# A change to a kernel

A Trainium2 kernel in Tile. Each change is traced through the code before it is run; then its result is given, and at the end why.

## The inputs

From the reference program:

~~~python
D_MODEL = 1024
BATCH = 1
SEQ = 512
DEPTH = 2
DEC_BATCH = 1
DEC_SEQ = 512
PAST_LEN = 128
N_MIXERS = 2
EXPAND = 2
D_INNER = EXPAND * D_MODEL
N_HEADS = 8
DA_HEAD_DIM = D_INNER // (2 * N_HEADS)
DA_V_DIM = 2 * DA_HEAD_DIM
DA_QK_WIDTH = 2 * N_HEADS * DA_HEAD_DIM
DA_IN = 2 * DA_QK_WIDTH + 2 * D_INNER
ROPE_THETA = 10000.0
Q_BLOCK = 128
RET_QK_DIM = D_MODEL // N_HEADS
RET_V_DIM = D_INNER // N_HEADS
RET_QK_WIDTH = N_HEADS * RET_QK_DIM
RET_IN = 2 * RET_QK_WIDTH + 2 * D_INNER
RET_CHUNK = 128
RET_ROT_BASE = 10000.0
N_ATTN_LAYERS = (DEPTH + 1) // 2
N_RET_LAYERS = DEPTH // 2
NORM_EPS = 1e-6
SUBLN_EPS = 1e-5
kernel_name = "diffattn_retnet_bidir_encoder"
_drawn_inputs = setup_inputs
def setup_inputs(seed: int = 0) -> dict:
    key = jax.random.key(seed)
    ks = jax.random.split(key, 16)
    f32 = jnp.float32
    base_decay = jnp.log(-jnp.log1p(-(2.0 ** (-5.0 - jnp.arange(N_HEADS, dtype=f32)))))
    return {
        "x_prompt": jax.random.normal(ks[0], (BATCH, SEQ, D_MODEL), f32),
        "x_sample": jax.random.normal(ks[1], (DEC_BATCH, DEC_SEQ, D_MODEL), f32),
        "norm_g": 1.0 + 0.02 * jax.random.normal(ks[2], (DEPTH, D_MODEL), f32),
        "da_w_in": jax.random.normal(ks[3], (N_ATTN_LAYERS, D_MODEL, DA_IN), f32) * D_MODEL ** -0.5,
        "da_lambda_q1": 0.1 * jax.random.normal(ks[4], (N_ATTN_LAYERS, DA_HEAD_DIM), f32),
        "da_lambda_k1": 0.1 * jax.random.normal(ks[5], (N_ATTN_LAYERS, DA_HEAD_DIM), f32),
        "da_lambda_q2": 0.1 * jax.random.normal(ks[6], (N_ATTN_LAYERS, DA_HEAD_DIM), f32),
        "da_lambda_k2": 0.1 * jax.random.normal(ks[7], (N_ATTN_LAYERS, DA_HEAD_DIM), f32),
        "da_subln_g": 1.0 + 0.02 * jax.random.normal(ks[8], (N_ATTN_LAYERS, DA_V_DIM), f32),
        "da_w_out": jax.random.normal(ks[9], (N_ATTN_LAYERS, D_INNER, D_MODEL), f32) * D_INNER ** -0.5,
        "ret_w_in": jax.random.normal(ks[10], (N_RET_LAYERS, D_MODEL, RET_IN), f32) * D_MODEL ** -0.5,
        "ret_decay_fwd": base_decay[None] + 0.1 * jax.random.normal(ks[11], (N_RET_LAYERS, N_HEADS), f32),
        "ret_decay_bwd": base_decay[None] + 0.1 * jax.random.normal(ks[12], (N_RET_LAYERS, N_HEADS), f32),
        "ret_subln_g": 1.0 + 0.02 * jax.random.normal(ks[13], (N_RET_LAYERS, RET_V_DIM), f32),
        "ret_w_out": jax.random.normal(ks[14], (N_RET_LAYERS, D_INNER, D_MODEL), f32) * D_INNER ** -0.5,
        "final_norm_g": 1.0 + 0.02 * jax.random.normal(ks[15], (D_MODEL,), f32),
    }
def setup_inputs(seed=0):
    import zlib
    import numpy as np
    out = dict(_drawn_inputs(seed))
    spreads = {}
    factors = {'da_lambda_q1': 6.61, 'da_subln_g': 5.263, 'ret_subln_g': 5.626, 'final_norm_g': 2.862}
    for name, (base, spread) in spreads.items():
        noise = np.random.default_rng([zlib.crc32(name.encode()), seed]).standard_normal(out[name].shape)
        drawn = base * np.exp(spread * noise) if base else spread * noise
        out[name] = __import__('jax').numpy.asarray(drawn.astype(out[name].dtype))
    for name, factor in factors.items():
        out[name] = (out[name] * factor).astype(out[name].dtype)
    return out
~~~

## The kernel

This version passes the check below. Lines that stand in the diff are not repeated here, as marked.

~~~python
# ... lines 1 to 3 stand in the diff
import concourse.tile as tile
from concourse import mybir
from concourse._compat import with_exitstack
F32 = mybir.dt.float32
F32R = mybir.dt.float32r
AF = mybir.ActivationFunctionType
ALU = mybir.AluOpType
AX = mybir.AxisListType
P = 128
S = 512
D = 1024
KT = D // P
NT = S // P
NH = 8
NG = 2
DI = 2048
SC = P ** -0.5
# ... lines 21 to 26 stand in the diff
    ctx: ExitStack,
    tc: tile.TileContext,
    x_prompt, x_sample, norm_g, da_w_in, lq1, lk1, lq2, lk2, da_subln_g, da_w_out,
    ret_w_in, decay_fwd, decay_bwd, ret_subln_g, ret_w_out, final_norm_g,
    rope_tab, rot_tab, ident_in, dist_in,
    y_prompt, y_sample,
):
    nc = tc.nc
    xs = (x_prompt, x_sample)
# ... lines 36 to 42 stand in the diff
        cnt[0] += 1
        return f"{s}_{cnt[0]}"
    def raw_t(shape):
        return wk.tile(shape, F32, tag="raw", name=nm("raw"), bufs=3)
    def ws_t(shape):
        return wk.tile(shape, F32R, tag="ws", name=nm("ws"), bufs=4)
    def pj_t():
        return pj.tile([P, S], F32, tag="pj", name=nm("pj"))
    def tmp_t(dt=F32):
        return wk.tile([P, S], F32, tag="sw", name=nm("sw"), bufs=1)
    def col(n=1, tag="c", bufs=2):
        return wk.tile([P, n], F32, tag=tag, name=nm(tag), bufs=bufs)
    ident = cp.tile([P, P], F32, tag="ident", name="ident")
    nc.sync.dma_start(ident, ident_in)
    rows = wk.tile([P, P], F32, tag="on", name="rows")
# ... lines 58 to 73 stand in the diff
    nc.vector.memset(mhalf, -0.5)
    gps = pj_t()
# ... lines 76 to 90 stand in the diff
            h = hh[:, k % 2, :]
# ... lines 92 to 101 stand in the diff
        m = col(n, tag=f"ms{n}")
        nc.vector.tensor_scalar(m, ss, 1.0 / D, eps, op0=ALU.mult, op1=ALU.add)
        r = col(n, tag=f"rstd{n}")
        nc.gpsimd.tensor_tensor(r, m, mhalf[:, 0:n], op=ALU.pow)
        return r
    def load_x(g):
        out = []
        for t in range(NT):
            xt = cp.tile([P, D], F32, tag=f"qk{4 * g + t}", name=nm("xnat"))
# ... lines 111 to 130 stand in the diff
            r = raw_t([P, 4, P])
            nc.sync.dma_start(
                r, w[half * 512:(half + 1) * 512, c0:c0 + P].rearrange("(k p) c -> p k c", p=P))
            s = ws_t([P, 2, 4, P])
            if deint:
                rv = r.rearrange("p k (i two) -> p k two i", two=2)
                hv = s[:, 0].rearrange("p k (two i) -> p k two i", two=2)
                lo = s[:, 1].rearrange("p k (two i) -> p k two i", two=2)
            else:
                rv, hv, lo = r, s[:, 0], s[:, 1]
            nc.scalar.copy(hv, rv)
# ... lines 142 to 148 stand in the diff
            ps = pj_t()
            for k in range(KT):
                for i, (a, b) in enumerate(PASSES):
                    nc.tensor.matmul(
                        ps, ws[k // 4][:, a, k % 4, :], hT[g][:, b, k, :],
# ... lines 154 to 177 stand in the diff
                r, w[q * 256:(q + 1) * 256, c0:c0 + 256].rearrange("(k p) c -> p k c", p=P))
# ... lines 179 to 202 stand in the diff
    def gate_steps(w, c0, e, sg):
        def ev(g, ps):
            th = junk(S)
            nc.scalar.activation(th, ps, AF.Tanh, scale=0.5)
            nc.vector.scalar_tensor_tensor(
                sg[g][:, e, :], th, 1.0, ps, op0=ALU.add, op1=ALU.mult)
        return proj_steps(w, c0 + e * P, ev)
    def run(gen):
        for _ in gen:
            pass
# ... lines 213 to 309 stand in the diff
    ls = cp.tile([P, 2], F32, tag="ls", name="ls")
    nc.vector.tensor_reduce(ls, lp, op=ALU.add, axis=AX.X)
    nc.scalar.activation(ls, ls, AF.Exp)
    neglam = cp.tile([P, 1], F32, tag="neglam", name="neglam")
    nc.vector.tensor_tensor(neglam, ls[:, 1:2], ls[:, 0:1], op=ALU.subtract)
    nc.vector.tensor_scalar(neglam, neglam, -LAMBDA_INIT, None, op0=ALU.add)
    lr = cp.tile([P, 2, NH], F32, tag="lr", name="lr")
    nc.scalar.activation(lr, dec, AF.Exp)
# ... lines 318 to 441 stand in the diff
        mid2 = wk.tile([P, P], F32, tag="on", name=nm("mid2"), bufs=2)
        nc.vector.tensor_scalar(mid, Fd[:, 384:512], 0.0, lr[:, 0, h:h + 1], op0=ALU.max, op1=ALU.mult)
        nc.vector.tensor_scalar(mid2, Fd[:, 384:512], 0.0, lr[:, 1, h:h + 1], op0=ALU.min, op1=ALU.mult)
        nc.vector.tensor_tensor(mid, mid, mid2, op=ALU.add)
# ... lines 446 to 452 stand in the diff
        aTs = {}
        for g in range(NG):
            for j in range(NT):
                s = sc.tile([P, S], F32, tag="sc", name=nm("s2"), bufs=2)
                for i, (a, b) in enumerate(PASSES):
# ... lines 458 to 465 stand in the diff
                nc.vector.tensor_tensor(aT[:, 1, :], t1, aT[:, 0, :].bitcast(F32), op=ALU.subtract)
                aTs[g, j] = aT
                step(fill[g], 2)
# ... lines 469 to 479 stand in the diff
        ons = {}
# ... lines 481 to 507 stand in the diff
_OUTS = [((1, S, D), 'float32'), ((1, S, D), 'float32')]
def _tables():
    import numpy as np
    pos = np.arange(S, dtype=np.float32)[:, None]
    def tab(inv):
        ang = (pos * inv[None, :].astype(np.float32)).astype(np.float32).astype(np.float64)
        c = np.cos(ang).astype(np.float32).T
        s = np.sin(ang).astype(np.float32).T
        return np.ascontiguousarray(np.stack([np.concatenate([c, c]), np.concatenate([s, -s])]))
    half = P // 2
    inv1 = (10000.0 ** (-np.arange(0, P, 2, dtype=np.float64) / P)).astype(np.float32)
    lin = (np.arange(half, dtype=np.float32) / np.float32(half - 1)).astype(np.float64)
    inv2 = np.float32(1.0) / (10000.0 ** lin).astype(np.float32)
    dist = np.arange(896, dtype=np.float32)[None, :] - 384.0 - np.arange(P, dtype=np.float32)[:, None]
    return [("rope", tab(inv1)), ("rot", tab(inv2)), ("ident", np.eye(P, dtype=np.float32)),
            ("dist", np.ascontiguousarray(dist.astype(np.float32)))]
def kernel(**inputs):
    import numpy as _np
    import concourse.bacc as _bacc
    import concourse.tile as _tile
    from concourse import mybir as _mybir
    from concourse.bass_utils import run_bass_kernel_spmd as _run
    nc = _bacc.Bacc("TRN2", target_bir_lowering=False, num_devices=1, dynamic_dma_scratch_size=1024)
    arrays, args = {}, []
    named = [(n, _np.ascontiguousarray(_np.asarray(inputs[n]))) for n in _INS] + _tables()
    for name, a in named:
        arrays[f"in_{name}_dram"] = a
        args.append(nc.dram_tensor(f"in_{name}_dram", a.shape, _mybir.dt.from_np(a.dtype), kind="ExternalInput").ap())
    for i, (shape, dtype) in enumerate(_OUTS):
        dt = _mybir.dt.from_np(_np.dtype(dtype))
        args.append(nc.dram_tensor(f"out_{i}_dram", shape, dt, kind="ExternalOutput").ap())
    with _tile.TileContext(nc) as tc:
        trunk_kernel(tc, *args)
    r = _run(nc, [arrays], core_ids=[0])
    got = tuple(r.results[0][f"out_{i}_dram"] for i in range(len(_OUTS)))
    return got
~~~

## The check

Each version is built for the chip and then run in the instruction-level simulator with its race detector on. The run must end, and the outputs must be finite and agree with the reference within bounds. A version can fail by a data race, a semaphore race, a deadlock, NaN or inf, wrong values, a read of memory that it has not written, or a refusal by the build. The simulator fills memory that was never written with NaN and refuses most reads of bytes that still belong to an earlier tile. Tile gives a tile its slot at its first write; tiles of one tag take their slots in the order in which the code first writes them, while other ready work may be reordered; a deadlock over slots is found when the kernel is built.

## Change 1, to the kernel above

~~~diff
--- before.py
+++ after.py
@@ -1,3 +1,4 @@
+import itertools
 import math
 from contextlib import ExitStack
 import concourse.bass as bass
@@ -21,6 +22,11 @@
 EPS = 1e-6
 SUB_EPS = 1e-5
 LAMBDA_INIT = 0.8 - 0.6 * math.exp(-0.3 * 0)
+MAN = [mybir.EngineType.PE, mybir.EngineType.DVE, mybir.EngineType.Activation]
+FILL = [(2, 2, 0, 0), (0, 2, 0, 0), (0, 1, 0, 0), (0, 2, 0, 0), (0, 1, 0, 0), (0, 2, 0, 1), (0, 1, 0, 1),
+        (0, 2, 0, 0), (2, 2, 0, 0), (4, 0, 1, 0)]
+FILL_LAST = [(0, 3, 0, 0), (0, 2, 0, 0), (0, 1, 0, 0), (0, 1, 0, 0), (0, 1, 0, 1), (0, 0, 0, 1), (0, 1, 0, 1),
+             (0, 1, 0, 1), (1, 1, 1, 0), (0, 2, 0, 0)]
 PASSES = ((0, 0), (0, 1), (1, 0))
 @with_exitstack
 def trunk_kernel(
@@ -36,7 +42,7 @@
     ys = (y_prompt, y_sample)
     cp = ctx.enter_context(tc.tile_pool(name="cp", bufs=1))
     wk = ctx.enter_context(tc.tile_pool(name="wk", bufs=2))
-    pj = ctx.enter_context(tc.tile_pool(name="pj", bufs=4, space=bass.MemoryType.PSUM))
+    pj = ctx.enter_context(tc.tile_pool(name="pj", bufs=3, space=bass.MemoryType.PSUM))
     sc = ctx.enter_context(tc.tile_pool(name="sc", bufs=1, space=bass.MemoryType.PSUM))
     cnt = [0]
     def nm(s):
@@ -58,16 +64,6 @@
     nc.scalar.dma_start(rows[0:16, :], norm_g.rearrange("l (k p) -> (l k) p", p=P))
     nc.scalar.dma_start(rows[16:18, :], da_subln_g.rearrange("l (k p) -> (l k) p", p=P))
     nc.scalar.dma_start(rows[18:20, :], ret_subln_g.rearrange("l (k p) -> (l k) p", p=P))
-    cos = cp.tile([P, S], F32, tag="cos", name="cos1")
-    sin = cp.tile([P, S], F32, tag="sin", name="sin1")
-    nc.scalar.dma_start(cos, rope_tab[0])
-    nc.scalar.dma_start(sin, rope_tab[1])
-    lv = wk.tile([P, 4, P], F32, tag="sw", name="lv", bufs=1)
-    for i, l in enumerate((lq1, lk1, lq2, lk2)):
-        nc.scalar.dma_start(lv[:, i, :], l[0:1, :].partition_broadcast(P))
-    dec = cp.tile([P, 2, NH], F32, tag="dec", name="dec")
-    nc.scalar.dma_start(dec[:, 0, :], decay_fwd[0:1, :].partition_broadcast(P))
-    nc.scalar.dma_start(dec[:, 1, :], decay_bwd[0:1, :].partition_broadcast(P))
     ones = cp.tile([P, P], F32, tag="ones", name="ones")
     nc.vector.memset(ones, 1.0)
     mhalf = cp.tile([P, NT], F32, tag="mhalf", name="mhalf")
@@ -76,15 +72,18 @@
     nc.tensor.transpose(gps[:, 0:20], rows[0:20, :], ident[0:20, 0:20])
     gcol = cp.tile([P, 20], F32, tag="gcol", name="gcol")
     nc.vector.tensor_copy(gcol[:, 0:16], gps[:, 0:16])
-    nc.vector.tensor_scalar(gcol[:, 16:18], gps[:, 16:18], 0.5 * (1.0 - LAMBDA_INIT), None, op0=ALU.mult)
-    nc.vector.tensor_scalar(gcol[:, 18:20], gps[:, 18:20], 0.5, None, op0=ALU.mult)
+    nc.vector.tensor_scalar(gcol[:, 16:18], gps[:, 16:18], 8.0 * (1.0 - LAMBDA_INIT), None, op0=ALU.mult)
+    nc.vector.tensor_scalar(gcol[:, 18:20], gps[:, 18:20], 8.0, None, op0=ALU.mult)
+    hT = {}
+    tabs = {}
     xT = [cp.tile([P, KT, S], F32, tag=f"xT{g}", name=f"xT{g}") for g in range(NG)]
     def bcast_col(R, t, c):
         dg = wk.tile([P, P], F32, tag="on", name=nm("dg"), bufs=2)
         nc.vector.tensor_scalar(dg, ident, c, None, op0=ALU.mult)
         nc.tensor.matmul(R[:, t * P:(t + 1) * P], ones, dg, start=True, stop=True)
-    def make_h(g, layer, R):
-        hT = cp.tile([P, 2, KT, S], F32R, tag=f"hT{g}", name=nm(f"hT{g}"))
+    def normalise(g, layer, R):
+        new_h(g)
+        hg = hT[g]
         for k in range(KT):
             if k % 2 == 0:
                 hh = cp.tile([P, 2, S], F32, tag=f"p{k // 2 % 2}", name=nm("h"))
@@ -92,10 +91,11 @@
             nc.vector.scalar_tensor_tensor(
                 h, xT[g][:, k, :], gcol[:, layer * KT + k:layer * KT + k + 1], R,
                 op0=ALU.mult, op1=ALU.mult)
-            nc.scalar.copy(hT[:, 0, k, :], h)
+            nc.scalar.copy(hg[:, 0, k, :], h)
             eng = nc.gpsimd if k % 2 == 0 else nc.vector
-            eng.tensor_tensor(hT[:, 1, k, :], h, hT[:, 0, k, :].bitcast(F32), op=ALU.subtract)
-        return hT
+            eng.tensor_tensor(hg[:, 1, k, :], h, hg[:, 0, k, :].bitcast(F32), op=ALU.subtract)
+    def new_R():
+        return sc.tile([P, S], F32, tag="sc", name=nm("R"), bufs=2)
     def junk(n):
         return wk.tile([P, n], F32, tag="th", name=nm("junk"), bufs=1)
     def rstd_of(ss, n, eps):
@@ -111,20 +111,27 @@
             nc.sync.dma_start(xt, xs[g][0, t * P:(t + 1) * P, :])
             out.append(xt)
         return out
-    def first_h(g, xnat):
-        R = sc.tile([P, S], F32, tag="sc", name=nm("R"), bufs=2)
-        for t in range(NT):
-            xt = xnat[t]
-            ss = col(1, tag="ssf")
-            jk = cp.tile([P, D], F32, tag="aT0", name=nm("jk"))
-            nc.scalar.activation(jk, xt, AF.Square, accum_out=ss)
-            for i in range(2):
-                ps = sc.tile([P, 4, P], F32, tag=("tp", "o")[i], name=nm("xtp"))
-                for k in range(4):
-                    nc.tensor.transpose(ps[:, k, :], xt[:, (4 * i + k) * P:(4 * i + k + 1) * P], ident)
-                nc.vector.tensor_copy(xT[g][:, 4 * i:4 * i + 4, t * P:(t + 1) * P], ps)
-            bcast_col(R, t, rstd_of(ss, 1, EPS))
-        return make_h(g, 0, R)
+    def load_tab(tab):
+        c = cp.tile([P, S], F32, tag="cos", name=nm("cos"))
+        s = cp.tile([P, S], F32, tag="sin", name=nm("sin"))
+        nc.sync.dma_start(c, tab[0])
+        nc.sync.dma_start(s, tab[1])
+        return c, s
+    def new_h(g):
+        hT[g] = cp.tile([P, 2, KT, S], F32R, tag=f"hT{g}", name=nm(f"hT{g}"))
+    def gain(layer, k):
+        return gcol[:, layer * KT + k:layer * KT + k + 1]
+    def raw_hi(g, layer, k, src):
+        nc.scalar.activation(hT[g][:, 0, k, :], src, AF.Copy, scale=gain(layer, k))
+    def raw_lo(g, layer, k, src):
+        nc.vector.scalar_tensor_tensor(
+            hT[g][:, 1, k, :], src, gain(layer, k), hT[g][:, 0, k, :].bitcast(F32),
+            op0=ALU.mult, op1=ALU.subtract)
+    def scaled_tab(g, R):
+        t = wk.tile([P, 2, S], F32, tag=f"sg{g}", name=nm("tabR"), bufs=1)
+        for i in range(2):
+            nc.vector.tensor_tensor(t[:, i, :], R, tab[i], op=ALU.mult)
+        tabs[g] = t[:, 0, :], t[:, 1, :]
     def load_cols(w, c0, deint=False):
         out = []
         for half in range(2):
@@ -142,7 +149,7 @@
             nc.gpsimd.tensor_tensor(lo, rv, hv.bitcast(F32), op=ALU.subtract)
             out.append(s)
         return out
-    def proj_steps(w, c0, evac, deint=False, piece=6, ws=None):
+    def proj_steps(w, c0, evac, deint=False, piece=3, ws=None, late=None):
         ws = ws or load_cols(w, c0, deint)
         n = 0
         for g in range(NG):
@@ -154,24 +161,30 @@
                         start=(k == 0 and i == 0), stop=(k == KT - 1 and i == 2))
                     n += 1
                     if k == KT - 1 and i == 2:
-                        evac(g, ps)
+                        if late is None:
+                            evac(g, ps)
+                        else:
+                            late[g] = lambda g=g, ps=ps: evac(g, ps)
                     if n % piece == 0:
                         yield
     def proj_T(w, c0, evac, deint=False):
         for _ in proj_steps(w, c0, evac, deint):
             pass
-    def rope(dst, ps):
+    def rope(dst, ps, scaled, g):
+        cos, sin = tabs[g]
         t2 = wk.tile([P, S], F32, tag="sw", name=nm("t2"), bufs=1)
         t1 = wk.tile([P, S], F32, tag="t1", name=nm("t1"), bufs=1)
-        nc.vector.tensor_tensor(t2[0:64, :], ps[64:128, :], sin[64:128, :], op=ALU.mult)
-        nc.vector.tensor_tensor(t2[64:128, :], ps[0:64, :], sin[0:64, :], op=ALU.mult)
-        nc.vector.tensor_tensor(t1, ps, cos, op=ALU.mult)
+        for o, p, tb in ((t2[0:64, :], ps[64:128, :], sin[64:128, :]),
+                         (t2[64:128, :], ps[0:64, :], sin[0:64, :]), (t1, ps, cos)):
+            if scaled:
+                nc.vector.scalar_tensor_tensor(o, p, SC, tb, op0=ALU.mult, op1=ALU.mult)
+            else:
+                nc.vector.tensor_tensor(o, p, tb, op=ALU.mult)
         nc.gpsimd.tensor_tensor(t1, t1, t2, op=ALU.add)
         nc.scalar.copy(dst[:, 0, :], t1)
         nc.gpsimd.tensor_tensor(dst[:, 1, :], t1, dst[:, 0, :].bitcast(F32), op=ALU.subtract)
-    def proj_v(w, c0):
-        vt = [wk.tile([P, 2, NT, 256], F32R, tag=f"v{g}", name=nm("v"), bufs=1) for g in range(NG)]
-        pss = [[pj_t() for _ in range(2)] for _ in range(NG)]
+    def v_weights(w, c0):
+        ws = []
         for q in range(4):
             r = raw_t([P, 2, 256])
             nc.sync.dma_start(
@@ -179,24 +192,25 @@
             s = ws_t([P, 2, 2, 256])
             nc.scalar.copy(s[:, 0], r)
             nc.gpsimd.tensor_tensor(s[:, 1], r, s[:, 0].bitcast(F32), op=ALU.subtract)
-            for kl in range(2):
-                k = 2 * q + kl
-                for g in range(NG):
-                    for t in range(NT):
-                        ps = pss[g][t // 2]
-                        for i, (a, b) in enumerate(PASSES):
-                            nc.tensor.matmul(
-                                ps[:, (t % 2) * 256:(t % 2) * 256 + 256],
-                                hT[g][:, b, k, t * P:(t + 1) * P], s[:, a, kl, :],
-                                start=(k == 0 and i == 0 and t % 2 == 0),
-                                stop=(k == KT - 1 and i == 2), skip_group_check=True)
-        for g in range(NG):
-            for u in range(2):
-                ps = pss[g][u].rearrange("p (t e) -> p t e", t=2)
-                nc.scalar.copy(vt[g][:, 0, 2 * u:2 * u + 2, :], ps)
-                nc.vector.tensor_tensor(
-                    vt[g][:, 1, 2 * u:2 * u + 2, :], ps,
-                    vt[g][:, 0, 2 * u:2 * u + 2, :].bitcast(F32), op=ALU.subtract)
+            ws.append(s)
+        return ws
+    def proj_v(ws, g):
+        vt = wk.tile([P, 2, NT, 256], F32R, tag=f"v{g}", name=nm("v"), bufs=1)
+        pss = [pj_t() for _ in range(2)]
+        for k in range(KT):
+            for t in range(NT):
+                for i, (a, b) in enumerate(PASSES):
+                    nc.tensor.matmul(
+                        pss[t // 2][:, (t % 2) * 256:(t % 2) * 256 + 256],
+                        hT[g][:, b, k, t * P:(t + 1) * P], ws[k // 2][:, a, k % 2, :],
+                        start=(k == 0 and i == 0 and t % 2 == 0),
+                        stop=(k == KT - 1 and i == 2), skip_group_check=True)
+        for u in range(2):
+            ps = pss[u].rearrange("p (t e) -> p t e", t=2)
+            nc.scalar.copy(vt[:, 0, 2 * u:2 * u + 2, :], ps)
+            nc.vector.tensor_tensor(
+                vt[:, 1, 2 * u:2 * u + 2, :], ps,
+                vt[:, 0, 2 * u:2 * u + 2, :].bitcast(F32), op=ALU.subtract)
         return vt
     def new_sg():
         return [wk.tile([P, 2, S], F32, tag=f"sg{g}", name=nm("sg"), bufs=1) for g in range(NG)]
@@ -213,97 +227,202 @@
     def step(gen, n=1):
         for _ in range(n):
             next(gen, None)
-    def norm_o(o, scale_col):
+    def norm_stats(o, scale_col=None):
         ss = col(tag="css")
         if scale_col is None:
-            nc.scalar.activation(junk(256), o, AF.Square, accum_out=ss)
+            nc.scalar.activation(junk(256), o[:, 0:256], AF.Square, accum_out=ss)
         else:
-            nc.scalar.activation(junk(256), o, AF.Square, scale=scale_col, accum_out=ss)
+            nc.scalar.activation(junk(256), o[:, 0:256], AF.Square, scale=scale_col, accum_out=ss)
+        nc.gpsimd.tensor_scalar(ss, ss, 256 * SUB_EPS, None, op0=ALU.add)
         rs = col(tag="crs")
-        nc.gpsimd.tensor_scalar(ss, ss, 256 * SUB_EPS, None, op0=ALU.add)
         nc.gpsimd.tensor_tensor(rs, ss, mhalf[:, 0:1], op=ALU.pow)
+        if scale_col is None:
+            return rs
         rr = col(tag="crr")
-        if scale_col is None:
-            nc.vector.tensor_scalar(rr, rs, 16.0, None, op0=ALU.mult)
-        else:
-            nc.vector.tensor_scalar(rr, rs, scale_col, 16.0, op0=ALU.mult, op1=ALU.mult)
+        nc.gpsimd.tensor_tensor(rr, rs, scale_col, op=ALU.mult)
+        return rr
+    def norm_apply(o, rr):
         on = wk.tile([P, 256], F32, tag="on", name=nm("on"), bufs=2)
-        nc.scalar.activation(on, o, AF.Copy, scale=rr)
+        nc.scalar.activation(on, o[:, 0:256], AF.Copy, scale=rr)
         return on
-    def gate_o(on, sg, oT, t):
-        tp = sc.tile([P, S], F32, tag="tp", name=nm("tpo"))
+    def turn_o(o, on):
         for e in range(2):
-            nc.tensor.transpose(tp[:, e * P:(e + 1) * P], on[:, e * P:(e + 1) * P], ident)
+            nc.tensor.transpose(o[:, 256 + e * P:256 + (e + 1) * P], on[:, e * P:(e + 1) * P], ident)
+    def gate_o(o, sg, oT, t, gc, lo_eng):
         og = wk.tile([P, 2, P], F32, tag="og", name=nm("og"), bufs=1)
-        nc.vector.tensor_tensor(
-            og, tp[:, 0:256].rearrange("p (e q) -> p e q", e=2), sg[:, :, t * P:(t + 1) * P], op=ALU.mult)
+        for e in range(2):
+            nc.vector.scalar_tensor_tensor(
+                og[:, e, :], o[:, 256 + e * P:256 + (e + 1) * P], gcol[:, gc + e:gc + e + 1],
+                sg[:, e, t * P:(t + 1) * P], op0=ALU.mult, op1=ALU.mult)
         hi = oT[:, 0, :, t * P:(t + 1) * P]
         nc.scalar.copy(hi, og)
-        nc.gpsimd.tensor_tensor(oT[:, 1, :, t * P:(t + 1) * P], og, hi.bitcast(F32), op=ALU.subtract)
+        lo_eng.tensor_tensor(oT[:, 1, :, t * P:(t + 1) * P], og, hi.bitcast(F32), op=ALU.subtract)
     def new_oT():
         return [wk.tile([P, 2, 2, S], F32R, tag=f"oT{g}", name=nm("oT"), bufs=1) for g in range(NG)]
-    def out_weights(w, h, gc, q):
+    def out_weights(w, h, q):
         r = raw_t([P, 2, 256])
         nc.sync.dma_start(
             r, w[h * 256:(h + 1) * 256, q * 256:(q + 1) * 256].rearrange("(e p) c -> p e c", p=P))
         s = ws_t([P, 2, 2, 256])
-        for e in range(2):
-            g1 = gcol[:, gc + e:gc + e + 1]
-            nc.scalar.activation(s[:, 0, e, :], r[:, e, :], AF.Copy, scale=g1)
-            nc.vector.scalar_tensor_tensor(
-                s[:, 1, e, :], r[:, e, :], g1, s[:, 0, e, :].bitcast(F32),
-                op0=ALU.mult, op1=ALU.subtract)
+        nc.scalar.copy(s[:, 0], r)
+        nc.gpsimd.tensor_tensor(s[:, 1], r, s[:, 0].bitcast(F32), op=ALU.subtract)
         return s
-    def out_unit(s, q, m, g, oT):
-        dm = 2 * q + m
+    def out_mm(s, m, oTg):
         ps = pj_t()
         n = 0
         for e in range(2):
             for a, b in PASSES:
-                nc.tensor.matmul(ps, s[:, a, e, m * P:(m + 1) * P], oT[g][:, b, e, :],
+                nc.tensor.matmul(ps, s[:, a, e, m * P:(m + 1) * P], oTg[:, b, e, :],
                                  start=(n == 0), stop=(n == 5))
                 n += 1
+        return ps
+    def add_x(g, dm, ps):
         nc.vector.tensor_tensor(xT[g][:, dm, :], ps, xT[g][:, dm, :], op=ALU.add)
-    def out_proj(w, h, gc, oT):
+    def out_proj(w, h, oT, ws):
         for q in range(4):
-            s = out_weights(w, h, gc, q)
-            for m in range(2):
-                for g in range(NG):
-                    out_unit(s, q, m, g, oT)
-    def last_out_steps(ws, wargs, g, oT, after):
-        if not ws:
-            ws.extend(out_weights(*wargs, q) for q in range(4))
+            if len(ws) <= q:
+                ws.append(out_weights(w, h, q))
+            for g in range(NG):
+                for m in range(2):
+                    add_x(g, 2 * q + m, out_mm(ws[q], m, oT[g]))
+    def last_out_steps(w, h, g, oT, ws, res, layer=None):
+        sums = []
+        def take(dm, ps):
+            add_x(g, dm, ps)
+            if layer is not None:
+                if dm == 0:
+                    new_h(g)
+                raw_hi(g, layer, dm, xT[g][:, dm, :])
+                raw_lo(g, layer, dm, xT[g][:, dm, :])
+            sq = wk.tile([P, S], F32, tag=("sw", "th")[dm % 2], name=nm("sq"), bufs=1)
+            nc.scalar.activation(sq, xT[g][:, dm, :], AF.Square)
+            if dm == 0:
+                acc = wk.tile([P, S], F32, tag="t1", name=nm("acc"), bufs=1)
+                nc.gpsimd.tensor_copy(acc, sq)
+                sums.append(acc)
+            elif dm < KT - 1:
+                nc.gpsimd.tensor_tensor(sums[0], sums[0], sq, op=ALU.add)
+            else:
+                sums.append(sq)
+        prev = None
+        for n in range(KT):
+            q, m = divmod(n, 2)
+            if len(ws) <= q:
+                ws.append(out_weights(w, h, q))
+            ps = out_mm(ws[q], m, oT[g])
+            if prev:
+                take(*prev)
+            prev = (n, ps)
+            yield
+        take(*prev)
         ssp = pj_t()
-        for q in range(4):
-            for m in range(2):
-                out_unit(ws[q], q, m, g, oT)
-                sum_sq(g, 2 * q + m, ssp)
-                yield
-        ss = ssp[:, 0:2 * NT].rearrange("p (t two) -> p t two", two=2)[:, :, 0]
-        after(g, rstd_of(ss, NT, EPS))
-    def sum_sq(g, dm, ssp):
-        sq = wk.tile([P, S], F32, tag=("sw", "t1")[dm % 2], name=nm("sq"), bufs=1)
-        nc.scalar.activation(sq, xT[g][:, dm, :], AF.Square)
-        for t in range(NT):
-            nc.tensor.matmul(ssp[:, 2 * t:2 * t + 2], sq[:, t * P:(t + 1) * P], ones[:, 0:2],
-                             start=(dm == 0 and t == 0), stop=(dm == KT - 1), skip_group_check=True)
+        for i, sq in enumerate(sums):
+            for t in range(NT):
+                nc.tensor.matmul(ssp[:, 2 * t:2 * t + 2], sq[:, t * P:(t + 1) * P], ones[:, 0:2],
+                                 start=(i == 0 and t == 0), stop=(i == 1), skip_group_check=True)
+        res[g] = rstd_of(ssp[:, 0:2 * NT].rearrange("p (t two) -> p t two", two=2)[:, :, 0], NT, EPS)
     def qk_t(i):
         return cp.tile([P, 2, S], F32R, tag=f"qk{i}", name=nm("qk"))
     w1 = da_w_in[0]
     wo1 = da_w_out[0]
-    def qk_steps(h, c, qk, ws=None):
+    def qk_steps(h, c, qk, ws=None, late=None):
         j, which = c // 2, c % 2
         def ev(g, ps):
             d = qk_t(4 * g + 2 * j + which)
             qk[g, j, which] = d
-            rope(d, ps)
-        return proj_steps(w1, which * DI + (2 * h + j) * P, ev, ws=ws)
-    xnat0 = load_x(0)
-    ws0 = load_cols(w1, 0)
-    xnat1 = load_x(1)
-    hT = [first_h(0, xnat0), first_h(1, xnat1)]
+            rope(d, ps, which == 0, g)
+        return proj_steps(w1, which * DI + (2 * h + j) * P, ev, ws=ws, late=late)
+    c0, c1 = None, None
+    xnat = {0: load_x(0)}
+    wq, wk0 = load_cols(w1, 0), load_cols(w1, DI)
+    tab = load_tab(rope_tab)
+    xnat[1] = load_x(1)
+    lv = wk.tile([P, 4, P], F32, tag="th", name="lv", bufs=1)
+    for i, l in enumerate((lq1, lk1, lq2, lk2)):
+        nc.sync.dma_start(lv[:, i, :], l[0:1, :].partition_broadcast(P))
+    dec = cp.tile([P, 2, NH], F32, tag="dec", name="dec")
+    nc.sync.dma_start(dec[:, 0, :], decay_fwd[0:1, :].partition_broadcast(P))
+    nc.sync.dma_start(dec[:, 1, :], decay_bwd[0:1, :].partition_broadcast(P))
+    rcol = {}
+    def first_sq(g, t):
+        ss = col(1, tag="ssf", bufs=4)
+        jk = cp.tile([P, D], F32, tag="aT0", name=nm("jk"))
+        nc.scalar.activation(jk, xnat[g][t], AF.Square, accum_out=ss)
+        nc.gpsimd.tensor_scalar(ss, ss, 1.0 / D, EPS, op0=ALU.mult, op1=ALU.add)
+        r = col(1, tag="rsf", bufs=4)
+        nc.gpsimd.tensor_tensor(r, ss, mhalf[:, 0:1], op=ALU.pow)
+        rcol[g, t] = r
+    def first_T(g, k, tag, bufs):
+        pool = pj if tag == "pj" else sc
+        ps = pool.tile([P, S], F32, tag=tag, name=nm("xtp"), bufs=bufs)
+        for t in range(NT):
+            nc.tensor.transpose(ps[:, t * P:(t + 1) * P], xnat[g][t][:, k * P:(k + 1) * P], ident)
+        return ps
+    def first_R(g):
+        R = new_R()
+        for t in range(NT):
+            bcast_col(R, t, rcol[g, t])
+        return R
     qk_next = {}
-    run(qk_steps(0, 0, qk_next, ws0))
+    Rs = {}
+    BANKS = [("tp", 1), ("o", 2), ("o", 2), ("sc", 2), ("sc", 2), ("pj", 3), ("pj", 3), ("tp", 1)]
+    with tc.manual_schedule(engines=set(MAN)):
+        new_h(0)
+        lq, lk = {}, {}
+        cq = qk_steps(0, 0, qk_next, wq, lq)
+        ck = qk_steps(0, 1, qk_next, wk0, lk)
+        for t in range(3):
+            first_sq(0, t)
+        ps = {}
+        def keep(g, k, on_act):
+            (nc.scalar.copy if on_act else nc.vector.tensor_copy)(xT[g][:, k, :], ps[g, k])
+        for k in range(KT):
+            ps[0, k] = first_T(0, k, *BANKS[k])
+            raw_hi(0, 0, k, ps[0, k])
+            raw_lo(0, 0, k, ps[0, k])
+            if k == 3:
+                keep(0, 0, True)
+            if k >= 2:
+                step(cq)
+        first_sq(0, 3)
+        step(cq, 2)
+        for k in range(5, KT):
+            keep(0, k, True)
+        for k in range(1, 5):
+            keep(0, k, False)
+        step(ck, 2)
+        Rs[0] = first_R(0)
+        scaled_tab(0, Rs[0])
+        lq[0]()
+        for t in range(3):
+            first_sq(1, t)
+        step(ck, KT - 2)
+        lk[0]()
+        new_h(1)
+        for k in range(KT):
+            ps[1, k] = first_T(1, k, *BANKS[k % 3])
+            raw_hi(1, 0, k, ps[1, k])
+            raw_lo(1, 0, k, ps[1, k])
+            keep(1, k, k % 2 == 0)
+            if k >= 2:
+                step(cq)
+        first_sq(1, 3)
+        run(cq)
+        step(ck, 2)
+        Rs[1] = first_R(1)
+        scaled_tab(1, Rs[1])
+        lq[1]()
+        run(ck)
+        lk[1]()
+    rest = [qk_steps(0, c, qk_next) for c in (2, 3)]
+    for g in range(NG):
+        for c in rest:
+            step(c, KT)
+        normalise(g, 0, Rs[g])
+    for c in rest:
+        run(c)
+    for g in range(NG):
+        tabs[g] = tab
     lp = wk.tile([P, 2, P], F32, tag="on", name="lp", bufs=2)
     nc.vector.tensor_tensor(lp[:, 0, :], lv[:, 0, :], lv[:, 1, :], op=ALU.mult)
     nc.vector.tensor_tensor(lp[:, 1, :], lv[:, 2, :], lv[:, 3, :], op=ALU.mult)
@@ -318,124 +437,177 @@
     nc.vector.tensor_scalar(lr[:, 0, :], lr[:, 0, :], -1.0, None, op0=ALU.mult)
     for h in range(NH):
         qk, qk_next = qk_next, {}
-        for c in range(1, 4):
-            run(qk_steps(h, c, qk))
-        vt = proj_v(w1, 2 * DI + h * 256)
+        if h > 0:
+            for c in range(1, 4):
+                run(qk_steps(h, c, qk))
+        wv = v_weights(w1, 2 * DI + h * 256)
+        vt = [proj_v(wv, g) for g in range(NG)]
         sg = new_sg()
         run(gate_steps(w1, 3 * DI + h * 256, 0, sg))
         fill = gate_steps(w1, 3 * DI + h * 256, 1, sg)
         oT = new_oT()
         tiles = [(g, t) for g in range(NG) for t in range(NT)]
         st = [{} for _ in tiles]
-        def stage_a(i):
+        def scores(i):
             g, t = tiles[i]
-            p = cp.tile([P, 2, S], F32, tag=f"p{i % 2}", name=nm("p"))
-            sm = col(2, tag="sm")
+            st[i]['s'] = []
             for j in range(2):
                 s = sc.tile([P, S], F32, tag="sc", name=nm("sc"), bufs=2)
                 for n, (a, b) in enumerate(PASSES):
                     nc.tensor.matmul(
                         s, qk[g, j, 0][:, a, t * P:(t + 1) * P], qk[g, j, 1][:, b, :],
                         start=(n == 0), stop=(n == 2))
-                nm2 = col(tag="nm")
-                nc.vector.tensor_reduce(nm2, s, op=ALU.max, axis=AX.X, negate=True)
-                nb = col(tag="nb")
-                nc.vector.tensor_scalar(nb, nm2, SC, None, op0=ALU.mult)
-                nc.scalar.activation(p[:, j, :], s, AF.Exp, scale=SC, bias=nb, accum_out=sm[:, j:j + 1])
+                st[i]['s'].append(s)
+        def row_max(i):
+            st[i]['nm'] = []
+            for s in st[i]['s']:
+                m = col(tag="nm", bufs=4)
+                nc.vector.tensor_reduce(m, s, op=ALU.max, axis=AX.X, negate=True)
+                st[i]['nm'].append(m)
+        def exps(i):
+            p = cp.tile([P, 2, S], F32, tag=f"p{i % 2}", name=nm("p"))
+            sm = col(2, tag="sm")
+            for j in range(2):
+                nc.scalar.activation(p[:, j, :], st[i]['s'][j], AF.Exp, bias=st[i]['nm'][j],
+                                     accum_out=sm[:, j:j + 1])
+            st[i].update(p=p, sm=sm)
+        def combine(i):
+            p, sm = st[i]['p'], st[i]['sm']
             rc = col(2, tag="rc", bufs=4)
             nc.vector.reciprocal(rc, sm)
             cc = col(tag="cc")
             nc.vector.tensor_scalar(cc, sm[:, 0:1], rc[:, 1:2], neglam, op0=ALU.mult, op1=ALU.mult)
             nc.vector.scalar_tensor_tensor(p[:, 0, :], p[:, 1, :], cc, p[:, 0, :],
                                            op0=ALU.mult, op1=ALU.add)
-            st[i].update(p=p, rc=rc)
-        def stage_t(i):
+            st[i]['rc'] = rc
+        def transp(i):
             p = st[i]['p']
             tp = sc.tile([P, S], F32, tag="tp", name=nm("tpa"))
             for j in range(NT):
                 nc.tensor.transpose(tp[:, j * P:(j + 1) * P], p[:, 0, j * P:(j + 1) * P], ident)
+            st[i]['tp'] = tp
+        def a_hi(i):
             aT = cp.tile([P, 2, S], F32R, tag=f"aT{i % 2}", name=nm("aT"))
-            nc.scalar.copy(aT[:, 0, :], tp)
-            nc.vector.tensor_tensor(aT[:, 1, :], tp, aT[:, 0, :].bitcast(F32), op=ALU.subtract)
+            nc.scalar.copy(aT[:, 0, :], st[i]['tp'])
             st[i]['aT'] = aT
-        def stage_b(i):
+        def a_lo(i):
+            aT = st[i]['aT']
+            nc.vector.tensor_tensor(aT[:, 1, :], st[i]['tp'], aT[:, 0, :].bitcast(F32), op=ALU.subtract)
+        def av(i):
             g, t = tiles[i]
             aT = st[i]['aT']
-            o = sc.tile([P, 256], F32, tag="o", name=nm("o"))
+            o = sc.tile([P, S], F32, tag="o", name=nm("o"), bufs=2)
             n = 0
             for a, b in PASSES:
                 for j in range(NT):
-                    nc.tensor.matmul(o, aT[:, a, j * P:(j + 1) * P], vt[g][:, b, j, :],
+                    nc.tensor.matmul(o[:, 0:256], aT[:, a, j * P:(j + 1) * P], vt[g][:, b, j, :],
                                      start=(n == 0), stop=(n == 11))
                     n += 1
-            st[i]['on'] = norm_o(o, st[i]['rc'][:, 0:1])
-        def stage_c(i):
+            st[i]['o'] = o
+        def stats(i):
+            st[i]['rr'] = norm_stats(st[i]['o'], st[i]['rc'][:, 0:1])
+        def on_(i):
+            st[i]['on'] = norm_apply(st[i]['o'], st[i]['rr'])
+        def turn(i):
+            turn_o(st[i]['o'], st[i]['on'])
+        def gated(i):
             g, t = tiles[i]
-            gate_o(st[i]['on'], sg[g], oT[g], t)
+            gate_o(st[i]['o'], sg[g], oT[g], t, 16, nc.gpsimd)
         N = len(tiles)
         last = h == NH - 1
+        wso = []
+        rs = {}
+        step(fill, 8)
         if last:
-            wso = []
-            hT2 = []
-            def after(g, rstd):
-                R = sc.tile([P, S], F32, tag="sc", name=nm("R"), bufs=2)
-                for t in range(NT):
-                    bcast_col(R, t, rstd[:, t:t + 1])
-                hT2.append(make_h(g, 1, R))
-            fill2 = last_out_steps(wso, (wo1, h, 16), 0, oT, after)
+            fill2 = last_out_steps(wo1, h, 0, oT, wso, rs, 1)
         else:
-            fill2 = qk_steps(h + 1, 0, qk_next)
-        for i in range(N + 2):
-            if i < N:
-                stage_a(i)
-            step(fill)
-            if i >= N - 1:
-                step(fill2, 3)
-            if 0 <= i - 1 < N:
-                stage_t(i - 1)
-            if 0 <= i - 2:
-                if i == 2:
-                    step(fill, 1)
-                stage_c(i - 2)
-            if 0 <= i - 1 < N:
-                stage_b(i - 1)
-        run(fill)
-        run(fill2)
+            fill2 = qk_steps(h + 1, 0, qk_next, load_cols(w1, 2 * (h + 1) * P))
+        fills = itertools.chain(fill, fill2)
+        def at(f, i):
+            if 0 <= i < N:
+                f(i)
+        def period(i):
+            f0, f1, f2, nw = (FILL_LAST if last else FILL)[i]
+            at(scores, i)
+            at(combine, i - 1)
+            at(row_max, i)
+            step(fills, f0)
+            at(transp, i - 1)
+            at(a_hi, i - 1)
+            at(on_, i - 2)
+            at(exps, i)
+            if i <= N:
+                at(gated, i - 3)
+            at(a_lo, i - 1)
+            step(fills, f1)
+            at(av, i - 1)
+            at(stats, i - 1)
+            at(turn, i - 2)
+            if i >= N:
+                at(gated, i - 2)
+            step(fills, f2)
+            for _ in range(nw):
+                wso.append(out_weights(wo1, h, len(wso)))
+        with tc.manual_schedule(engines=set(MAN)):
+            for i in range(N if last else N + 2):
+                period(i)
         if last:
-            run(last_out_steps(wso, (wo1, h, 16), 1, oT, after))
-            hT = hT2
-        else:
-            out_proj(wo1, h, 16, oT)
+            for i in range(N, N + 2):
+                period(i)
+        run(fills)
+        if not last:
+            out_proj(wo1, h, oT, wso)
+    def R_of(rstd):
+        R = new_R()
+        for t in range(NT):
+            bcast_col(R, t, rstd[:, t:t + 1])
+        return R
+    tab = load_tab(rot_tab)
     w2 = ret_w_in[0]
     wo2 = ret_w_out[0]
-    cos = cp.tile([P, S], F32, tag="cos", name="cos2")
-    sin = cp.tile([P, S], F32, tag="sin", name="sin2")
-    nc.sync.dma_start(cos, rot_tab[0])
-    nc.sync.dma_start(sin, rot_tab[1])
     def ret_qk_steps(h, which, qk):
         def ev(g, ps):
             d = qk_t(2 * g + which)
             qk[g, which] = d
-            rope(d, ps)
+            rope(d, ps, which == 1, g)
         return proj_steps(w2, which * D + h * P, ev, deint=True)
-    fg = None
-    def finish(g, rstd):
+    out1 = last_out_steps(wo1, NH - 1, 1, oT, wso, rs, 1)
+    step(out1, 2)
+    Rs = {0: R_of(rs[0])}
+    scaled_tab(0, Rs[0])
+    run(out1)
+    qk_next = {}
+    qs, ks = ret_qk_steps(0, 0, qk_next), ret_qk_steps(0, 1, qk_next)
+    step(qs, KT)
+    Rs[1] = R_of(rs[1])
+    scaled_tab(1, Rs[1])
+    step(ks, KT)
+    normalise(0, 1, Rs[0])
+    run(qs)
+    run(ks)
+    normalise(1, 1, Rs[1])
+    for g in range(NG):
+        tabs[g] = tab
+    def finish_steps(g, rstd):
         for t in range(NT):
             y = cp.tile([P, D], F32, tag=f"qk{4 * g + t}", name=nm("y"))
             for i in range(2):
-                ps = pj_t()
+                ps = sc.tile([P, S], F32, tag=("sc", "o")[i], name=nm("yps"), bufs=2)
                 for k in range(4):
                     nc.tensor.transpose(
                         ps[:, k * P:(k + 1) * P], xT[g][:, 4 * i + k, t * P:(t + 1) * P], ident)
-                nc.vector.scalar_tensor_tensor(
-                    y[:, i * S:(i + 1) * S], ps, rstd[:, t:t + 1], fg[:, i * S:(i + 1) * S],
-                    op0=ALU.mult, op1=ALU.mult)
-            nc.sync.dma_start(ys[g][0, t * P:(t + 1) * P, :], y)
-    qk_next = {}
-    run(ret_qk_steps(0, 0, qk_next))
+                yi, fi = y[:, i * S:(i + 1) * S], fg[:, i * S:(i + 1) * S]
+                if i == 0 or t % 2 == 0:
+                    nc.vector.scalar_tensor_tensor(yi, ps, rstd[:, t:t + 1], fi, op0=ALU.mult, op1=ALU.mult)
+                else:
+                    nc.scalar.activation(yi, ps, AF.Copy, scale=rstd[:, t:t + 1])
+                    nc.gpsimd.tensor_tensor(yi, yi, fi, op=ALU.mult)
+                nc.sync.dma_start(ys[g][0, t * P:(t + 1) * P, i * S:(i + 1) * S], yi)
+            yield
     for h in range(NH):
         qk, qk_next = qk_next, {}
-        run(ret_qk_steps(h, 1, qk))
+        if h > 0:
+            run(ret_qk_steps(h, 1, qk))
         Fd = cp.tile([P, 896], F32, tag="p0", name=nm("F"))
         nc.sync.dma_start(Fd, dist_in)
         mid = wk.tile([P, P], F32, tag="og", name=nm("mid"), bufs=1)
@@ -446,7 +618,8 @@
         nc.scalar.activation(Fd[:, 0:384], Fd[:, 0:384], AF.Exp, scale=lr[:, 1, h:h + 1])
         nc.scalar.activation(Fd[:, 512:896], Fd[:, 512:896], AF.Exp, scale=lr[:, 0, h:h + 1])
         nc.scalar.activation(Fd[:, 384:512], mid, AF.Exp)
-        vt = proj_v(w2, 2 * D + h * 256)
+        wv = v_weights(w2, 2 * D + h * 256)
+        vt = [proj_v(wv, g) for g in range(NG)]
         sg = new_sg()
         oT = new_oT()
         fill = [gate_steps(w2, 2 * D + DI + h * 256, e, sg) for e in range(2)]
@@ -458,8 +631,7 @@
                     nc.tensor.matmul(s, qk[g, 1][:, a, j * P:(j + 1) * P], qk[g, 0][:, b, :],
                                      start=(i == 0), stop=(i == 2))
                 t1 = wk.tile([P, S], F32, tag="t1", name=nm("rt"), bufs=1)
-                nc.vector.scalar_tensor_tensor(
-                    t1, s, SC, Fd[:, 384 - P * j:896 - P * j], op0=ALU.mult, op1=ALU.mult)
+                nc.vector.tensor_tensor(t1, s, Fd[:, 384 - P * j:896 - P * j], op=ALU.mult)
                 tag = f"qk{4 + j}" if g == 0 else ("p1", "aT0", "aT1", "qk1")[j]
                 aT = cp.tile([P, 2, S], F32R, tag=tag, name=nm("aTr"))
                 nc.scalar.copy(aT[:, 0, :], t1)
@@ -469,11 +641,12 @@
         for f in fill:
             run(f)
         last = h == NH - 1
+        wso = []
+        rs = {}
         if last:
             fg = cp.tile([P, D], F32, tag="p0", name="fg")
             nc.sync.dma_start(fg, final_norm_g.rearrange("(a d) -> a d", a=1).partition_broadcast(P))
-            wso = []
-            fill2 = last_out_steps(wso, (wo2, h, 18), 0, oT, finish)
+            fill2 = last_out_steps(wo2, h, 0, oT, wso, rs)
         else:
             fill2 = ret_qk_steps(h + 1, 0, qk_next)
         tiles = [(g, t) for g in range(NG) for t in range(NT)]
@@ -481,27 +654,33 @@
         for i in range(len(tiles) + 2):
             if i < len(tiles):
                 g, t = tiles[i]
-                if i % 2 == 0:
-                    o = sc.tile([P, 256], F32, tag="o", name=nm("o"))
-                else:
-                    o = sc.tile([P, 256], F32, tag="sc", name=nm("o"), bufs=2)
+                o = sc.tile([P, S], F32, tag=("o", "sc")[i % 2], name=nm("o"), bufs=2)
                 n = 0
                 for a, b in PASSES:
                     for j in range(NT):
-                        nc.tensor.matmul(o, aTs[g, j][:, a, t * P:(t + 1) * P], vt[g][:, b, j, :],
+                        nc.tensor.matmul(o[:, 0:256], aTs[g, j][:, a, t * P:(t + 1) * P], vt[g][:, b, j, :],
                                          start=(n == 0), stop=(n == 11))
                         n += 1
-                ons[i] = norm_o(o, None)
+                ons[i] = o, norm_apply(o, norm_stats(o))
             if i >= 6:
                 step(fill2, 2)
             if i >= 2:
                 g, t = tiles[i - 2]
-                gate_o(ons[i - 2], sg[g], oT[g], t)
+                o, on = ons[i - 2]
+                turn_o(o, on)
+                gate_o(o, sg[g], oT[g], t, 18, nc.vector)
         run(fill2)
         if last:
-            run(last_out_steps(wso, (wo2, h, 18), 1, oT, finish))
+            out1 = last_out_steps(wo2, h, 1, oT, wso, rs)
+            step(out1, 2)
+            fin = finish_steps(0, rs[0])
+            for _ in range(KT):
+                step(out1)
+                step(fin)
+            run(out1)
+            run(finish_steps(1, rs[1]))
         else:
-            out_proj(wo2, h, 18, oT)
+            out_proj(wo2, h, oT, wso)
 _INS = ['x_prompt', 'x_sample', 'norm_g', 'da_w_in', 'da_lambda_q1', 'da_lambda_k1', 'da_lambda_q2',
         'da_lambda_k2', 'da_subln_g', 'da_w_out', 'ret_w_in', 'ret_decay_fwd', 'ret_decay_bwd',
         'ret_subln_g', 'ret_w_out', 'final_norm_g']
~~~

### Trace

1. Hunks, in the diff's order.
 - Imports, `MAN`, `FILL`, `FILL_LAST`: engine set and step counts.
 - PSUM pool `pj` goes from 4 to 3 bufs.
 - Table, lambda and decay loads move; `lv` goes from tag `sw` to `th`.
 - `gcol[:, 16:20]` is scaled by 8 instead of 0.5.
 - `make_h` becomes `normalise`, `new_h`, `raw_hi`, `raw_lo`, `scaled_tab`.
 - `proj_steps` has piece 3 and `late`; `rope` takes `scaled, g`; `proj_v` runs per g.
 - Norm and gate are split: `turn_o` writes columns 256:512 of `o`, and the gain moves from the output weights to the gate.
 - `last_out_steps` is pipelined and can write raw `hT`.
 - The first phase, the attention loop (`period`), the start of layer 2 and the finish are rewritten.

2. PSUM banks. `pj` 3, `sc` 2, `tp` 1 and `o` 2 make 8, the stated bank count. Every use passes matching bufs: `first_T` takes (`tp`,1), (`o`,2), (`sc`,2), (`pj`,3), and the others agree. This fits.

3. SBUF in bytes, columns padded to 32.
 - cp: xT 32768, hT 65536, qk 32768, aT 8192, p 8192, cos/sin 4096, ident/ones 1024, small tiles about 320: 152896.
 - wk: raw 6144, ws 16384, sw/t1/th 6144, on 2048, og 1024, v 16384, sg 8192, oT 16384: 72704.
 - Columns: `ssf`, `rsf`, `nm`, `rc` at 128 each, plus seven tags at 64: 960.
 - The total is 226560. 224 KiB is 229376, less `dynamic_dma_scratch_size=1024` gives 228352. Growth over the passing code is about 128 bytes (`nb`, `ms1`, `rstd1` gone; `ssf`, `nm`, `rsf` larger). It fits with about 1,600 to spare.

4. Scale algebra. `rope(d, ps, which == 0, g)` multiplies q by SC, so `exps` without scale and with bias `-max` is the same softmax. Retention scales k (`which == 1`) and drops SC from the decay multiply. Formerly 16 · 0.5 was split between `rr` and gcol; now it is 8.0. The gain sits on the transposed tile, where the partition is the value dimension, so `gcol[:, gc+e:gc+e+1]` matches. Values agree.

5. Does the raw h give correct q and k? The per-position rstd R is constant down a column, so it commutes with the projection, and `scaled_tab` multiplies cos and sin by it. `late` delays the evacuation until `tabs[g]` exists: `scaled_tab(0, Rs[0])` precedes `lq[0]()` and `lk[0]()`, and likewise for g=1. Each projection has 24 matmuls per g, so 8 yields per g. For g=0, cq gets 6 in the loop and then 2; ck gets 2 and then 6. At k=2 the step reads h block 0; at k=7 it reads block 5. All were already written.

6. Slots of the first phase. `ps[0,7]` needs `tp` back from `ps[0,0]`; `keep(0, 0, True)` runs at k=3, after both `raw_hi` and `raw_lo`. `pj` holds cq's accumulator, `ps[0,5]` and `ps[0,6]`, three exactly. ck starts after `keep(0,5..7)`. `R` takes `sc` after keep 3 and 4. All eight `keep` calls occur: 0, then 5-7, then 1-4. For g=1 the banks cycle `tp,o,o` with `keep` in the same trip. `Rs[0]` and `Rs[1]` hold both `sc` slots until `normalise`, and nothing in between asks for `sc`. `lq[0]` writes qk0, held by `xnat[0][0]`, whose last reads (`first_T`, `first_sq(0,3)`) are earlier in the code. Program order is therefore a valid order for the three manual engines.

7. `lv` in `th`: does `junk` claim the slot before `lp` reads it? `first_sq` uses `jk` in `aT0`, rope uses `sw` and `t1`, and normalise uses p0/p1. The first `junk` comes with gates, after `lp`. Closed.

8. `rest`: for g=0 `step(c, KT)` evacuates with raw `hT[0]` and scaled `tabs[0]`, then `normalise(0)` replaces it. g=1 follows the same way, then `tabs[g] = tab`. The c=2,3 weights take the four `ws` slots freed by cq and ck.

9. Attention `period`, o lifetime: `av(i)` runs at period i+1, `on_` and `turn` at i+2, `gated` at i+3 before `av(i+2)`. Two slots suffice. Period 8 runs `gated(5)`, `av(7)`, then `gated(6)`; period 9 runs `gated(7)`. All eight occur once. The lower half of `o` is read by `stats` and `on_` before `turn` transposes into the upper half; the Trainium skill's PSUM page says a start flag clears bits, not data, and no accumulation remains open in that bank.
 `tp`: `a_lo(i-1)` precedes `transp(i)`. `p{i%2}`: `transp(i-2)` ran at period i-1. `sm`, `rc`, `crr` and `on` have enough buffers.

10. Fill counts. After `step(fill, 8)`, 8 nexts remain. FILL cumulates 4, 6, 7, 9, 10, 12, 13, 15, 19, 24, which is 8 for the gate plus 16 for q. The g=1 gate half completes in period 3, and tile 4 is gated in period 7. The q evacuation of g=0 (next 16) falls in period 8, after `scores(7)`, so qk0 is free; qk4 comes in period 9. `ws`: gate 2 plus the prefetched q 2; `wso` entries in periods 5 and 6 use the gate's two slots, released by then. No cycle.

11. Last head. FILL_LAST cumulates 3, 5, 6, 7, 8, 8, 9, 10, 13, 15. The first `out_mm` on `oT[0]` runs in period 6 after `gated(3)` in that period. `wso` already has two entries. `new_h(0)` in period 7 replaces an `hT[0]` last read by the gate's g=0 half. `take` keeps two `pj` tiles, and `ssp` comes after. `acc` in `t1` meets no rope before it is freed. The sum of squares uses dm 0-6 in `acc` and dm 7 in `sq`; only the first ssp matmul starts the bank, the other columns overwrite, and the second pass adds. Correct.

12. Layer 2. Raw `hT` uses `gain(1, k)` on the finished `xT`. `qs` and `ks` run g=0 with scaled tabs, `normalise(0)` follows, then g=1, then `normalise(1)`. `sg0` as `tabR` follows the last gate. The rot tables replace cos and sin after the last rope of layer 1.

13. Retention loop: is `on` with 2 bufs a cycle? on(2) needs on(0), whose `turn_o` stands later in the code. This block is not manually scheduled: `turn_o(0)` writes only the existing `o` and depends on nothing of on(2), so it can go first. `o` and `sc` alternate, two live tiles each. No cycle.

14. Finish. `fg` is loaded before use, y tags qk0-7 are free after the last av, and `ps` moves to `sc`/`o`. GpSimd operands (`yi`, `ss`, `acc`) are all SBUF, as the Trainium skill's GPSIMD page requires. `rs[0]` exists after `run(fill2)`.

15. Forecast. No fault was found. The riskiest new access is the reuse of `o` across av, turn and gate under a fixed engine order; `at(gated, i - 3)` before `at(av, i - 1)` closes it. What remains uncertain is how `manual_schedule` treats slots in detail, and the thin SBUF margin. The version is expected to pass.

Verdict before the run: it passes the check (chance of passing: 83 in 100).

### Result

The version passed the check.

## Why change 1 passed

A near version deadlocked:

~~~text
DeadlockException: Deadlock detected!
Tile raw_100_531 (needed by I-532, InstDMACopy from kernel.py::139) is waiting for a slot of tag 'raw' of pool 'wk' (bufs=3); all of that tag's slots are held by raw_90_482, raw_92_487, raw_98_526.
Tile cos_2017_10762 (needed by I-10764, InstDMACopy from kernel.py::117) is waiting for a slot of tag 'cos' of pool 'cp' (bufs=1); all of that tag's slots are held by cos_14_113.
Tile sin_2018_10763 (needed by I-10765, InstDMACopy from kernel.py::118) is waiting for a slot of tag 'sin' of pool 'cp' (bufs=1); all of that tag's slots are held by sin_15_114.
[cut]
~~~

From that version to this one:

~~~diff
--- before.py
+++ after.py
@@ -338,5 +338,5 @@
     tab = load_tab(rope_tab)
     xnat[1] = load_x(1)
-    lv = wk.tile([P, 4, P], F32, tag="sw", name="lv", bufs=1)
+    lv = wk.tile([P, 4, P], F32, tag="th", name="lv", bufs=1)
     for i, l in enumerate((lq1, lk1, lq2, lk2)):
         nc.sync.dma_start(lv[:, i, :], l[0:1, :].partition_broadcast(P))
~~~

The place most easily broken is the slot of `lv`. It is filled early and read only by the two `lp` multiplies on the Vector engine, which stand after the `tc.manual_schedule(engines=set(MAN))` block. `lv` keeps its slot until then.

Inside that block `lq[0]()` calls `rope`, whose `t2` takes tag `"sw"` with `bufs=1`. If `lv` held `"sw"`, `t2` would need `lp` to run, while `lp` takes tag `"on"` and so is first written after the `dg` tiles of `first_R(1)`, which the block's fixed Vector order puts after that `t2`: a cycle. The passing line is `lv = wk.tile([P, 4, P], F32, tag="th", ...)`. In the block nothing takes `"th"`; its next user is `junk(S)` in `gate_steps`, after `lp`.

The near version differs only in that tag. Its message names blocked `raw`, `cos` and `sin` tiles, with the rest cut, and does not print `sw`. Those waits are likely downstream: unfinished projections keep weight slots, and `cos_14_113` and `sin_15_114` stay in use.

The old kernel also had `lv` in `"sw"` and `lp` after a `rope`, but no manual block stood there, so the ready `lp` could go first.

The rule comes from the text of the check (one tag's tiles are first written in code order; other ready work may move) and from the code's manual block. How it fixes engine order is inferred from the pair.

On a chip. No chip run of this version is shown, and a pass in the simulator leaves that open.

The trace in hindsight. The forecast was right. Step 7 decided it: it asked whether anything takes `"th"` before `lp` and found the first `junk` after it. It did not explain why `"sw"` would fail, and step 15 named the reuse of `o` as the riskiest access instead.

Step 3, "Growth over the passing code is about 128 bytes", is false. `ssf`, `nm`, `nb`, `ms1` and `rstd1` took 320 bytes; `ssf`, `rsf` and `nm` now take 384, so growth is 64. The total of 226560 holds.

Step 6, "whose last reads (`first_T`, `first_sq(0,3)`)", is false for `xnat[0][0]`: its square is `first_sq(0, 0)`. The order still holds.

The pass settles the SBUF fit and slot order under `manual_schedule`.

To carry over. When engines are put under a manual schedule, check each single-buffer tile that is filled before the block and last read after it: if that read must wait for an instruction of the block, as `lp` does through tag `"on"`, neither that instruction nor one fixed ahead of it may need the tile's slot.
